# A change to a kernel

A Trainium2 kernel in Tile for eight cores. Each change is traced through the code before it is run; then its result is given, and at the end why.

## The inputs

From the reference program:

~~~python
D_MODEL = 1024
BATCH = 1
SEQ = 256
DEPTH = 2
D_MIX = D_MODEL
D_A = D_MIX // 4
H_A = 4
HD_A = D_A // H_A
CHUNK = 128
D_B = D_MIX // 2
H_B = 4
DH_B = D_B // (2 * H_B)
D_C = D_MIX // 4
G_C = 4
GD_C = D_C // G_C
POOL_WINDOWS = (2, 4, 8, 16)
D_IN = 2 * D_A + 3 * D_B + D_C
Q_BLOCK = 128
NUM_BUCKETS = 32
MAX_EXACT = NUM_BUCKETS // 2
MAX_DISTANCE = 128
D_FF = 2816
N_EXPERTS = 8
TOP_K = 2
D_FF_EXPERT = 3584
N_DENSE = (DEPTH + 1) // 2
N_MOE = DEPTH // 2
ALPHA = (2 * DEPTH) ** 0.25
BETA = (8 * DEPTH) ** -0.25
EPS = 1e-5
kernel_name = "hybrid_gmlp_diffattn_pool_moe_deepnorm"
F32 = jnp.float32
_drawn_inputs = setup_float32
def setup_float32(seed: int = 0) -> dict:
    key = jax.random.key(0)
    ks = jax.random.split(key, 24)
    nrm = lambda k, shape, sc: jax.random.normal(k, shape, F32) * sc
    return {
        "x": nrm(ks[0], (BATCH, SEQ, D_MODEL), 1.0),
        "w_in": nrm(ks[1], (DEPTH, D_MODEL, D_IN), D_MODEL ** -0.5),
        "w_out": nrm(ks[2], (DEPTH, D_MIX, D_MODEL), BETA * D_MIX ** -0.5),
        "gmlp_ws": nrm(ks[3], (DEPTH, H_A, CHUNK, CHUNK), CHUNK ** -0.5),
        "gmlp_bs": 1.0 + nrm(ks[4], (DEPTH, H_A, CHUNK), 0.02),
        "lam_q1": nrm(ks[5], (DEPTH, DH_B), 0.1),
        "lam_k1": nrm(ks[6], (DEPTH, DH_B), 0.1),
        "lam_q2": nrm(ks[7], (DEPTH, DH_B), 0.1),
        "lam_k2": nrm(ks[8], (DEPTH, DH_B), 0.1),
        "diff_subln_g": 1.0 + nrm(ks[9], (DEPTH, 2 * DH_B), 0.02),
        "rel_bias": nrm(ks[10], (NUM_BUCKETS, H_B), 0.5),
        "pool_w": nrm(ks[11], (DEPTH, G_C, GD_C, GD_C), GD_C ** -0.5),
        "pool_scale": 1.0 + nrm(ks[12], (DEPTH, D_C), 0.1),
        "ln1_g": 1.0 + nrm(ks[13], (DEPTH, D_MODEL), 0.02),
        "ln1_b": nrm(ks[14], (DEPTH, D_MODEL), 0.02),
        "ln2_g": 1.0 + nrm(ks[15], (DEPTH, D_MODEL), 0.02),
        "ln2_b": nrm(ks[16], (DEPTH, D_MODEL), 0.02),
        "ffn_w1": nrm(ks[17], (N_DENSE, D_MODEL, D_FF), D_MODEL ** -0.5),
        "ffn_w3": nrm(ks[18], (N_DENSE, D_MODEL, D_FF), D_MODEL ** -0.5),
        "ffn_w2": nrm(ks[19], (N_DENSE, D_FF, D_MODEL), BETA * D_FF ** -0.5),
        "router_w": nrm(ks[20], (N_MOE, D_MODEL, N_EXPERTS), D_MODEL ** -0.5),
        "moe_w1": nrm(ks[21], (N_MOE, N_EXPERTS, D_MODEL, D_FF_EXPERT), D_MODEL ** -0.5),
        "moe_w3": nrm(ks[22], (N_MOE, N_EXPERTS, D_MODEL, D_FF_EXPERT), D_MODEL ** -0.5),
        "moe_w2": nrm(ks[23], (N_MOE, N_EXPERTS, D_FF_EXPERT, D_MODEL), BETA * D_FF_EXPERT ** -0.5),
    }
def setup_float32(seed=0):
    import zlib
    import numpy as np
    out = dict(_drawn_inputs(seed))
    spreads = {}
    factors = {'gmlp_bs': 26.165, 'lam_q1': 2.706, 'diff_subln_g': 7.128, 'pool_scale': 3.912}
    for name, (base, spread) in spreads.items():
        noise = np.random.default_rng([zlib.crc32(name.encode()), seed]).standard_normal(out[name].shape)
        drawn = base * np.exp(spread * noise) if base else spread * noise
        out[name] = __import__('jax').numpy.asarray(drawn.astype(out[name].dtype))
    for name, factor in factors.items():
        out[name] = (out[name] * factor).astype(out[name].dtype)
    return out
def setup_inputs():
    return {k: jnp.asarray(v).astype(jnp.bfloat16) for k, v in setup_float32(0).items()}
~~~

## The kernel

This version passes the check below. Parts that the changes do not touch are left out, as marked.

~~~python
import math
import numpy as np
import ml_dtypes
from concourse import mybir, bass
BF = mybir.dt.bfloat16
F32 = mybir.dt.float32
U32 = mybir.dt.uint32
I32 = mybir.dt.int32
ACT = mybir.ActivationFunctionType
ALU = mybir.AluOpType
AX = mybir.AxisListType
ALPHA = 4.0 ** 0.25
EPS = 1e-5
NEG = -1e30
ALL8 = ("core_a", "core_b", "hbm")
HEAD = ("core_a", "core_b")
GROUPS = [list(range(8))]
PUMP = ((2, 10, 2, 9), (2,))
def input_shard_spec():
    return {
        "gmlp_ws": (None, HEAD, None, None),
        "gmlp_bs": (None, HEAD, None),
# ... lines 23 to 32 left out
def _bucket(d):
    if d < 16:
        return d
    v = 16 + int(math.log(np.float32(d) / 16) / math.log(128 / 16) * 16)
    return min(v, 31)
def _tables():
    cst = np.zeros((128, 7, 128), np.float32)
    cst[:, 0] = np.eye(128)
    cst[:, 1] = np.eye(128)[::-1]
    cst[:, 2] = 1.0 / 1024
    cst[:, 3] = 1.0 / 128
    cst[:, 4] = np.triu(np.ones((128, 128)), 1)
    cst[:, 5] = 1.0
    cst[:8, 6, 0:8] = np.triu(np.ones((8, 8)), 1)
    cst[:8, 6, 8:16] = np.triu(np.ones((8, 8)), 0)
    oh = np.zeros((2, 33, 2, 256), np.float32)
    for c in range(2):
        for j in range(256):
            d = 127 - j
            oh[c, _bucket(d) if d >= 0 else 32, 0, j] = 1
            d = 255 - j
            oh[c, _bucket(d) if c == 1 else 32, 1, j] = 1
    pm = np.zeros((8, 128, 2, 128), np.float32)
    for pid in range(8):
        h, c = divmod(pid, 2)
# ... lines 58 to 69 left out
def kernel(tc, ins, outs):
    nc = tc.nc
    out = outs[0]
    V, S, T, G, Q = nc.vector, nc.scalar, nc.tensor, nc.gpsimd, nc.sync
# ... lines 74 to 82 left out
    with st:
        wp = st.enter_context(tc.sbuf_pool(name="wp", bufs=1))
        sp = st.enter_context(tc.sbuf_pool(name="sp", bufs=1))
        EW = 7168 + 4096
        mega = wp.tile([128, 8, EW], BF, name="mega")
        def carve(e, lo, n, pat, **kw):
            return mega[:, e, lo:lo + n].rearrange(pat, **kw)
        early = [0]
        def E(shape, dt=BF):
            n = int(np.prod(shape[1:])) * (2 if dt == F32 else 1)
            lo = early[0]
            early[0] = lo + (n + 15) // 16 * 16
            assert early[0] <= EW
            a = mega[0:shape[0], 7, lo:lo + n]
            if dt == F32:
                a = a.bitcast(F32)
            names = "bcdefg"[:len(shape) - 1]
            return a.rearrange(f"p ({' '.join(names)}) -> p {' '.join(names)}", **dict(zip(names, shape[1:]))) if len(shape) > 2 else a
# ... lines 101 to 104 left out
        wo1 = wp.tile([128, 2, 1024], BF, name="wo1")
        wo = [carve(6, 7680, 2048, "p (k n) -> p k n", k=2), wo1[:]]
        cst = wp.tile([128, 7, 128], BF, name="cst")
        S.dma_start(out=cst[:], in_=cst_d[:, :, :])
        ident, anti, o1024, o128, tri, ones, tri8 = (cst[:, i, :] for i in range(7))
        rel = wp.tile([33, 1], BF, name="rel")
        V.memset(rel[32:33, :], NEG)
        S.dma_start(out=rel[0:32, :], in_=ins["rel_bias"][:, :])
        oh = E([33, 512], BF)
        S.dma_start(out=oh[:], in_=oh_d[bass.ds(cc_, 1), :, :, :].rearrange("o p a b -> (o p) (a b)"))
# ... lines 115 to 118 left out
        GRP = ((0, 128, 512), (128, 128, 1024), (448, 64, 256), (384, 64, 0), (256, 128, 1536), (512, 64, 2048))
        def load_wi(l, lo, hi):
            src = ins["w_in"][l, :, :].rearrange("(k p) n -> p k n", p=128)
            return [Q.dma_start(out=wi[l][:, :, off:off + n], in_=src[:, :, bass.ds(hh * n + base, n)]) for off, n, base in GRP[lo:hi]]
# ... lines 123 to 127 left out
        S.dma_start(out=lnrow[64:66, :], in_=ins["diff_subln_g"][:, :])
# ... lines 129 to 132 left out
        S.dma_start(out=wsn[:], in_=ins["gmlp_ws"][:, 0, :, :].rearrange("l t s -> t l s"))
        bsr = E([1, 2, 128], BF)
        G.dma_start(out=bsr[:], in_=ins["gmlp_bs"][:, :, :].rearrange("l o t -> o l t"))
        pm = E([128, 2, 128], BF)
        G.dma_start(out=pm[:], in_=pm_d[bass.ds(pid, 1), :, :, :].rearrange("o p a b -> (o p) a b"))
        pw = E([64, 2, 64], BF)
        G.dma_start(out=pw[:], in_=ins["pool_w"][:, 0, :, :].rearrange("l c d -> c l d"))
        psr = wp.tile([128, 2], BF, name="psr")
        G.dma_start(out=psr[64:128, :], in_=ins["pool_scale"][:, :].rearrange("l d -> d l"))
        def load_wo(l):
            w = ins["w_out"][l, :, :]
            held.append(Q.dma_start(out=wo[l][0:64, 0, :], in_=w[bass.ds(hh * 64, 64), :]))
            held.append(Q.dma_start(out=wo[l][64:128, 0, :], in_=w[bass.ds(hh * 64 + 768, 64), :]))
            held.append(Q.dma_start(out=wo[l][:, 1, :], in_=w[bass.ds(hh * 128 + 256, 128), :]))
# ... lines 147 to 150 left out
        held.append(Q.dma_start(out=f1, in_=ins["ffn_w1"][0, :, :].rearrange("(k p) n -> p k n", p=128)))
        held.append(Q.dma_start(out=f3, in_=ins["ffn_w3"][0, :, :].rearrange("(k p) n -> p k n", p=128)))
        held.append(Q.dma_start(out=f2[:, 0:2, :], in_=ins["ffn_w2"][0, 0:256, :].rearrange("(k p) n -> p k n", p=128)))
        held.append(Q.dma_start(out=f2[0:96, 2, :], in_=ins["ffn_w2"][0, 256:352, :]))
        rw = wp.tile([128, 8, 8], BF, name="rw")
        S.dma_start(out=rw[:], in_=ins["router_w"][0, :, :].rearrange("(k p) n -> p k n", p=128))
# ... lines 157 to 159 left out
        def pump(n, after=None):
            for i in range(min(n, len(pending))):
                d = pending.pop(0)()
                if after is not None and i < 3:
                    tc.add_manual_dep(d.ins, after.ins.name, dinfo, reason="pace")
                if len(issued) >= 3:
                    tc.add_manual_dep(d.ins, issued[-3].ins.name, dinfo, reason="pace")
                issued.append(d)
        def later(out, in_):
            pending.append(lambda: Q.dma_start(out=out, in_=in_))
        def load_moe(e):
            w13 = carve(e, 0, 7168, "p (k j n) -> p k j n", k=8, j=2)
            w2 = mega[0:112, e, 7168:EW].rearrange("p (k n) -> p k n", k=4)
            for j, n in enumerate(("moe_w1", "moe_w3")):
                src = ins[n][0, e, :, :].rearrange("(k p) n -> p k n", p=128)
                for k in range(0, 8, 4):
                    later(w13[:, k:k + 4, j, :], src[:, k:k + 4, :])
            src = ins["moe_w2"][0, e, :, :].rearrange("(k p) n -> p k n", p=112)
            for k in range(0, 4, 2):
                later(w2[:, k:k + 2, :], src[:, k:k + 2, :])
        src = ins["w_in"][1, :, :].rearrange("(k p) n -> p k n", p=128)
        for off, n, base in GRP:
            later(wi[1][:, :, off:off + n], src[:, :, bass.ds(hh * n + base, n)])
        src = ins["w_out"][1, :, :]
        later(wo[1][0:64, 0, :], src[bass.ds(hh * 64, 64), :])
        later(wo[1][64:128, 0, :], src[bass.ds(hh * 64 + 768, 64), :])
        later(wo[1][:, 1, :], src[bass.ds(hh * 128 + 256, 128), :])
        for e in range(8):
            load_moe(e)
        ps1 = ExitStack()
        pp = ps1.enter_context(tc.psum_pool(name="pp", bufs=2))
        def P(shape, dt=F32, tag="a"):
            return pp.tile(shape, dt, name=f"ps_{tag}", tag=tag)
# ... lines 193 to 196 left out
        xT = sp.tile([128, 8, 256], BF, name="xT", tag="xT")
# ... lines 198 to 203 left out
        resid = sp.tile([128, 8, 2, 16], F32, name="resid0", tag="xf")
# ... lines 205 to 207 left out
        S.copy(out=resid[:], in_=ptc[:])
# ... lines 209 to 211 left out
        V.tensor_copy(out=bvec[:], in_=pb[:])
# ... lines 213 to 216 left out
        for h in held:
            tc.add_manual_dep(h.ins, d.ins.name, mybir.DependencyInfo(mybir.DependencyClass.NoSync, mybir.DependencyReason.DATA), reason="bias first")
        epst = wp.tile([128, 1], F32, name="epst")
        V.memset(epst[:], EPS)
        def rsqrt(o, i):
            a = S.activation(o, i, ACT.Sqrt, bias=epst[0:o.shape[0]])
            V.reciprocal(o, o)
            return a
        junk = wp.tile([1, 8], F32, name="junk")
        def warm(f, x):
            S.activation(junk[0:1, 0:1], x, f, bias=epst[0:1], scale=0.0)
        lprod = E([1, 2, 128], F32)
        V.tensor_tensor(lprod[:], lamt[:, 0::2, :], lamt[:, 1::2, :], ALU.mult)
        lsum = wp.tile([1, 4], F32, name="lsum")
        V.tensor_reduce(out=lsum[:], in_=lprod[:].rearrange("o a (l d) -> o (a l) d", l=2), axis=AX.X, op=ALU.add)
        lexp = wp.tile([1, 4], F32, name="lexp")
        S.activation(lexp[:], lsum[:], ACT.Exp)
        lneg = wp.tile([1, 2], F32, name="lneg")
        warm(ACT.Gelu, lexp[0:1, 0:1])
        V.tensor_tensor(lneg[:], lexp[:, 2:4], lexp[:, 0:2], ALU.subtract)
        LI = [0.8 - 0.6 * math.exp(-0.3 * l) for l in range(2)]
# ... lines 238 to 241 left out
        nlam = wp.tile([128, 2], F32, name="nlam")
        V.tensor_copy(out=nlam[:], in_=plam[:])
        pln = P([128, 66], BF, "t")
        T.transpose(pln[:], lnrow[:], ident[0:66, 0:66])
        prm = wp.tile([128, 66], F32, name="prm")
        V.tensor_copy(out=prm[:], in_=pln[:])
        gq = wp.tile([128, 2], F32, name="gq")
# ... lines 249 to 251 left out
        psc = wp.tile([128, 2], F32, name="psc")
        V.tensor_copy(out=psc[64:128, :], in_=psr[64:128, :])
# ... lines 254 to 257 left out
        V.tensor_copy(out=wsT[:], in_=pws[:])
        for l in range(2):
            G.affine_select(out=wsT[:, l, :], in_=wsT[:, l, :], pattern=[[1, 128]], compare_op=ALU.is_ge, fill=0.0, base=0, channel_multiplier=-1)
        def allgather(src, dst, pat):
            with tc.collective(replica_groups=GROUPS, shared_outs=[dst], sems=1) as cc:
                inc = cc.remote_dma_broadcast_einops(dst, src, remote_sem=cc.sems[0], repeat=pat)
                cc.wait_inc(cc.sems[0], inc, acquire=[dst])
        def alltoall(src, dst, pat):
            with tc.collective(replica_groups=GROUPS, shared_outs=[dst], sems=1) as cc:
                inc = cc.remote_dma_broadcast_einops(dst, src, remote_sem=cc.sems[0], rearrange=pat)
                cc.wait_inc(cc.sems[0], inc, acquire=[dst])
        qz = []
        for l in range(2):
            z = E([128, 2, 128])
            G.memset(z[:], 0.0)
            qz.append(z)
        def silu(t, a):
            S.activation(t, a, ACT.Silu)
        mark = early[0]
        def mixer(l, xT, res):
            w = wi[l]
            early[0] = mark
            def projT(off, n, ntok, tag):
                p = P([n, ntok], F32, tag)
                for k in range(8):
                    T.matmul(p[:], lhsT=w[:, k, off:off + n], rhs=xT[:, k, 0:ntok], start=(k == 0), stop=(k == 7))
                return p
# ... lines 285 to 346 left out
            tc.add_manual_dep(rsqrt(mv[:, 1:2], mv[:, 1:2]).ins, ex.ins.name, mybir.DependencyInfo(mybir.DependencyClass.NoSync, mybir.DependencyReason.DATA), reason="one table load")
# ... lines 348 to 361 left out
            fo = sp.tile([128, 8, 8, 16], BF, name=f"fm{l}", tag="fo")
# ... lines 363 to 369 left out
            rc = sp.tile([128, 8, 8, 16], BF, name=f"rm{l}", tag="rc")
# ... lines 371 to 376 left out
        def lnorm(h, res, which, l):
# ... lines 378 to 388 left out
            m2 = sp.tile([128, 32], F32, name="m2", tag="m2")
            S.activation(m2[:], pst[:, 0, :], ACT.Square)
            rstd = sp.tile([128, 32], F32, name="rstd", tag="rstd")
# ... lines 392 to 402 left out
            xn = sp.tile([128, 8, 32], BF, name="xn", tag="xn")
            V.tensor_tensor(xn[:], t[:], b, ALU.add)
            xf = sp.tile([128, 8, 2, 16], F32, name="xf", tag="xf")
            G.tensor_tensor(xf[:].rearrange("p k c t -> p k (c t)"), t[:], b, ALU.add)
            return xn, xf
        def gather(xn, n):
            xA = sp.tile([128, 8, 8, 32], BF, name="xA" + n, tag="xA")
            allgather(xn[:].rearrange("p k t -> p (k t)"), xA[:].rearrange("p r k t -> p r (k t)"), "R p f -> S p R f")
            return xA
        def reduce_partials(fo):
            rc = sp.tile([128, 8, 256], BF, name="fr", tag="rc")
            alltoall(fo[:].rearrange("p s k t -> p s (k t)"), rc[:], "R p S t -> S p R t")
            pr = P([128, 8, 2, 16], F32, "a")
            for k in range(8):
                mm = T.matmul(pr[:].rearrange("p k c t -> p (k c t)"), lhsT=ident, rhs=rc[:, k, :], start=(k == 0), stop=(k == 7))
            pump(PUMP[0][2], mm)
            return pr
        xn, res = mixer(0, xT, resid)
        x1 = gather(xn, "a")
        hT = sp.tile([128, 3, 256], BF, name="hT", tag="hT")
        for f in range(3):
# ... lines 424 to 430 left out
            th = sp.tile([128, 256], F32, name="th", tag="th")
# ... lines 432 to 434 left out
        fo = sp.tile([128, 8, 8, 32], BF, name="fo", tag="fo")
# ... lines 436 to 446 left out
        xT1 = sp.tile([128, 8, 256], BF, name="xT1", tag="xT")
        x25 = x2[:].rearrange("p r k (c t) -> p k r c t", c=2)
        cp = V.tensor_copy(out=xT1[:, :, 0:128].rearrange("p k (r t) -> p k r t", r=8), in_=x25[:, :, :, bass.ds(cc_, 1), :].rearrange("p k r o t -> p k r (o t)"))
        S.copy(out=xT1[:, :, 128:256].rearrange("p k (r t) -> p k r t", r=8), in_=x25[:, :, :, bass.ds(1 - cc_, 1), :].rearrange("p k r o t -> p k r (o t)"))
        pump(PUMP[0][3], cp)
        xn, res = mixer(1, xT1, res)
        xg = gather(xn, "c")
        x3 = sp.tile([128, 8, 256], BF, name="x3", tag="xT")
        cp = V.tensor_copy(out=x3[:, 0:5, :].rearrange("p k (r t) -> p k r t", r=8), in_=xg[:, :, 0:5, :].rearrange("p r k t -> p k r t"))
        S.copy(out=x3[:, 5:8, :].rearrange("p k (r t) -> p k r t", r=8), in_=xg[:, :, 5:8, :].rearrange("p r k t -> p k r t"))
        pump(99, cp)
        iot = wp.tile([128, 128], F32, name="iot")
        G.iota(iot[:], pattern=[[1, 128]], base=0, channel_multiplier=0, allow_small_or_imprecise_dtypes=True)
# ... lines 460 to 463 left out
        lg = sp.tile([128, 2, 8], F32, name="lg")
        V.tensor_copy(out=lg[:], in_=plg[:])
        xn3 = sp.tile([128, 2, 8, 128], BF, name="xn3", tag="rc")
# ... lines 467 to 472 left out
        m8 = sp.tile([128, 2, 8], F32, name="m8")
        ix = sp.tile([128, 2, 8], U32, name="ix")
        for b in range(2):
            V.max(m8[:, b, :], lg[:, b, :])
            V.max_index(ix[:, b, :], m8[:, b, :], lg[:, b, :])
        ixf = sp.tile([128, 2, 2], F32, name="ixf")
        V.tensor_copy(out=ixf[:], in_=ix[:, :, 0:2])
        i8 = iot[:, 0:8].rearrange("p (o n) -> p o n", o=1).to_broadcast([128, 2, 8])
        e12 = sp.tile([128, 2, 2, 8], F32, name="e12")
        for j in range(2):
            V.tensor_tensor(e12[:, j, :, :], i8, ixf[:, :, j:j + 1].to_broadcast([128, 2, 8]), ALU.is_equal)
        sel = sp.tile([128, 2, 8], BF, name="sel")
        V.tensor_tensor(sel[:], e12[:, 0, :, :], e12[:, 1, :, :], ALU.add)
        ppos = P([128, 2, 8], F32, "a")
        T.matmul(ppos[:, 0, :], lhsT=tri, rhs=sel[:, 0, :], start=True, stop=True)
        T.matmul(ppos[:, 1, :], lhsT=ones, rhs=sel[:, 0, :], start=True, stop=False)
        T.matmul(ppos[:, 1, :], lhsT=tri, rhs=sel[:, 1, :], start=False, stop=True)
        pos = sp.tile([128, 2, 8], F32, name="pos")
        V.tensor_scalar(pos[:], sel[:], -1000.0, 1000.0, ALU.mult, ALU.add)
        V.tensor_tensor(pos[:], pos[:], ppos[:], ALU.add)
        OH = sp.tile([128, 2, 2, 8, 64], BF, name="OH", tag="fo")
        i64 = iot[:, 0:64].rearrange("p (o n) -> p o n", o=1).to_broadcast([128, 8, 64])
        for b in range(2):
            V.tensor_tensor(OH[:, 0, b, :, :], i64, pos[:, b, :].rearrange("p (e o) -> p e o", o=1).to_broadcast([128, 8, 64]), ALU.is_equal)
        dd = sp.tile([128, 2, 1], F32, name="dd")
        V.tensor_tensor(dd[:], m8[:, :, 1:2], m8[:, :, 0:1], ALU.subtract)
        S.activation(dd[:], dd[:], ACT.Exp)
        warm(ACT.Silu, dd[0:1, 0:1, 0])
        gg = sp.tile([128, 2, 2], F32, name="gg")
        V.tensor_scalar(gg[:, :, 0:1], dd[:], 1.0, None, ALU.add)
        V.reciprocal(gg[:, :, 0:1], gg[:, :, 0:1])
        V.tensor_tensor(gg[:, :, 1:2], dd[:], gg[:, :, 0:1], ALU.mult)
        gat = sp.tile([128, 2, 8], F32, name="gat")
        g2 = sp.tile([128, 2, 8], F32, name="g2t")
        G.tensor_tensor(gat[:], e12[:, 0, :, :], gg[:, :, 0:1].to_broadcast([128, 2, 8]), ALU.mult)
        G.tensor_tensor(g2[:], e12[:, 1, :, :], gg[:, :, 1:2].to_broadcast([128, 2, 8]), ALU.mult)
        G.tensor_tensor(gat[:], gat[:], g2[:], ALU.add)
        for b in range(2):
            G.tensor_tensor(OH[:, 1, b, :, :], OH[:, 0, b, :, :], gat[:, b, :].rearrange("p (e o) -> p e o", o=1).to_broadcast([128, 8, 64]), ALU.mult)
        pct = P([8, 1], F32, "a")
        for b in range(2):
            T.matmul(pct[:], lhsT=sel[:, b, :], rhs=ones[:, 0:1], start=(b == 0), stop=(b == 1))
        ov = sp.tile([8, 2], F32, name="ov")
        V.tensor_scalar(ov[:, 0:1], pct[:], 64.5, None, ALU.is_ge)
        V.tensor_scalar(ov[:, 1:2], pct[:], 192.5, None, ALU.is_ge)
        ovr = sp.tile([8, 128], BF, name="ovr")
        V.tensor_tensor(ovr[:], ov[:, 0:1].to_broadcast([8, 128]), ov[:, 1:2].to_broadcast([8, 128]), ALU.add)
        pO = P([128, 16], F32, "a")
        T.matmul(pO[:], lhsT=ovr[:], rhs=tri8[0:8, 0:16], start=True, stop=True)
        off = sp.tile([128, 16], F32, name="off")
        V.tensor_copy(out=off[:], in_=pO[:])
        eb = sp.tile([1, 8, 8], F32, name="eb")
        V.tensor_tensor(eb[:], off[0:1, 8:16].rearrange("p (o n) -> p o n", o=1).to_broadcast([1, 8, 8]), iot[0:1, 0:8].rearrange("p (n o) -> p n o", o=1).to_broadcast([1, 8, 8]), ALU.is_le)
        ebs = sp.tile([1, 8], F32, name="ebs")
        V.tensor_reduce(out=ebs[:], in_=eb[:], axis=AX.X, op=ALU.add)
        V.tensor_scalar(ebs[:], ebs[:], 7.0, None, ALU.min)
        ebi = sp.tile([1, 9], I32, name="ebi")
        V.tensor_copy(out=ebi[:, 0:8], in_=ebs[:])
        V.tensor_copy(out=ebi[:, 8:9], in_=off[0:1, 15:16])
        val = sp.tile([128, 2, 8], F32, name="val")
        V.tensor_scalar(val[:], pos[:], 64.0, -4096.0, ALU.is_lt, ALU.mult)
        V.tensor_tensor(val[:], val[:], pos[:], ALU.add)
        V.tensor_scalar(off[:, 0:8], off[:, 0:8], 128.0, -64.0, ALU.mult, ALU.add)
        V.tensor_tensor(val[:], val[:], off[:, 0:8].rearrange("p (o n) -> p o n", o=1).to_broadcast([128, 2, 8]), ALU.add)
        idx = sp.tile([128, 2, 2], F32, name="idx")
        for j in range(2):
            V.tensor_tensor(e12[:, j, :, :], e12[:, j, :, :], val[:], ALU.mult)
        V.tensor_reduce(out=idx[:], in_=e12[:], axis=AX.X, op=ALU.add)
        ps1.close()
        NS = 3
        NO = 7
        ereg = [nc.values_load(ebi[:, j:j + 1], engines=[mybir.EngineType.PE], min_val=0, max_val=7, skip_runtime_bounds_check_because="clamped to 0..7 above") for j in range(NO)]
        nov = nc.values_load(ebi[:, 8:9], min_val=0, max_val=7, skip_runtime_bounds_check_because="512 assignments fill at most 7 overflow blocks")
        with tc.psum_pool(name="pacc", bufs=1) as pacc, tc.psum_pool(name="pab", bufs=1) as pabp, tc.psum_pool(name="pt", bufs=2) as ptp:
            acc = [pacc.tile([128, 2, 256], F32, name=f"acc{j}") for j in range(4)]
            xgb = sp.tile([128, 2, 8, 128], BF, name="xgb", tag="xA")
            mbuf = sp.tile([128, 2048], BF, name="mbuf", tag="xT")
            gtb = sp.tile([128, 3, 256], BF, name="gtb")
            turn = [0]
            def slots(j):
                oo = mbuf[:, 1536:2048].rearrange("p (i b s) -> p i b s", i=2, b=2)
                o2 = mbuf[:, 1024:1280].rearrange("p (b s) -> p b s", b=2)
                for b in range(2):
                    V.tensor_scalar(oo[:, 1, b, :], iot[:], idx[:, 0, b:b + 1], -128.0 * j, ALU.subtract, ALU.is_equal)
                    V.tensor_scalar(o2[:, b, :], iot[:], idx[:, 1, b:b + 1], -128.0 * j, ALU.subtract, ALU.is_equal)
                V.tensor_tensor(oo[:, 0, :, :], oo[:, 1, :, :], o2[:], ALU.add)
                for b in range(2):
                    V.tensor_scalar(o2[:, b, :], o2[:, b, :], gg[:, b, 1:2], None, ALU.mult)
                    V.scalar_tensor_tensor(oo[:, 1, b, :], oo[:, 1, b, :], gg[:, b, 0:1], o2[:, b, :], ALU.mult, ALU.add)
                return [oo[:, 0, b, :] for b in range(2)], [oo[:, 1, b, :] for b in range(2)]
            def fetch(oh, ohg):
                xg = xgb[:, turn[0] % 2, :, :]
                for half in range(2):
                    pt = ptp.tile([128, 4, 128], F32, name="pg", tag="t")
                    for kk in range(4):
                        for b in range(2):
                            T.matmul(pt[:, kk, :], lhsT=xn3[:, b, half * 4 + kk, :], rhs=oh[b], start=(b == 0), stop=(b == 1))
                    (S.copy if half else V.tensor_copy)(out=xg[:, half * 4:half * 4 + 4, :], in_=pt[:])
                gt = gtb[:, turn[0] % 3, :]
                turn[0] += 1
                pt = ptp.tile([128, 2, 128], BF, name="pgt", tag="t")
                for b in range(2):
                    T.transpose(pt[:, b, :], ohg[b], ident)
                V.tensor_copy(out=gt, in_=pt[:].rearrange("p b t -> p (b t)"))
                return xg, gt
            def up(xg, ws):
                pa = pabp.tile([128, 2, 512], F32, name="pa", tag="pa")
                for k in range(8):
                    for j in range(2):
                        for w, s0, n in ws:
                            T.matmul(pa[s0:s0 + n, j, 0:448], lhsT=xg[:, k, s0:s0 + n], rhs=w(k, j), start=(k == 0), stop=(k == 7), skip_group_check=True)
                th = sp.tile([128, 448], F32, name="th2", tag="th")
                silu(th[:], pa[:, 0, 0:448])
                h = sp.tile([128, 448], BF, name="h", tag="h")
                V.tensor_tensor(h[:], th[:], pa[:, 1, 0:448], ALU.mult)
                return h
            def flip(h):
                pt = ptp.tile([112, 4, 128], BF, name="pht", tag="t")
                for f in range(4):
                    T.transpose(pt[:, f, :], h[:, f * 112:f * 112 + 112], ident)
                ht = sp.tile([112, 4, 128], BF, name="ht", tag="hT")
                S.copy(out=ht[:], in_=pt[:])
                return ht
            def down(ht, ws):
                y = mbuf[:, 0:1024]
                for half in range(2):
                    py = ptp.tile([128, 512], F32, name="py", tag="t")
                    for f in range(4):
                        for w, s0, n in ws:
                            T.matmul(py[s0:s0 + n, :], lhsT=ht[:, f, s0:s0 + n], rhs=w(f, half), start=(f == 0), stop=(f == 3), skip_group_check=True)
                    (V.tensor_copy if half else S.copy)(out=y[:, half * 512:half * 512 + 512], in_=py[:])
                return y
            def combine(y, gt, first=False, last=False):
                for j in range(8):
                    T.matmul(acc[j // 2][:, j % 2, :], lhsT=y[:, j * 128:j * 128 + 128], rhs=gt, start=(first and j % 2 == 0), stop=(last and j % 2 == 1), skip_group_check=True)
            def stat_up(p):
                return [((lambda k, j, e=2 * p + i: mega[:, e, k * 896 + j * 448:k * 896 + j * 448 + 448]), 64 * i, 64) for i in range(2)]
            def stat_dn(p):
                return [((lambda f, half, e=2 * p + i: mega[0:112, e, 7168 + f * 1024 + half * 512:7168 + f * 1024 + half * 512 + 512]), 64 * i, 64) for i in range(2)]
            def ov_up(j):
                return [((lambda k, jj: mega[:, bass.ds(ereg[j], 1), k * 896 + jj * 448:k * 896 + jj * 448 + 448].rearrange("p o n -> p (o n)")), 0, 128)]
            def ov_dn(j):
                return [((lambda f, half: mega[0:112, bass.ds(ereg[j], 1), 7168 + f * 1024 + half * 512:7168 + f * 1024 + half * 512 + 512].rearrange("p o n -> p (o n)")), 0, 128)]
            items = []
            for p in range(4):
                items.append((lambda p=p: ([OH[:, 0, b, 2 * p:2 * p + 2, :].rearrange("p e s -> p (e s)") for b in range(2)], [OH[:, 1, b, 2 * p:2 * p + 2, :].rearrange("p e s -> p (e s)") for b in range(2)]), stat_up(p), stat_dn(p)))
            for j in range(NS):
                items.append((lambda j=j: slots(j), ov_up(j), ov_dn(j)))
            prev = None
            with tc.manual_schedule(engines={mybir.EngineType.PE}):
                cur = fetch(*items[0][0]())
                for i, (oh, wu, wd) in enumerate(items):
                    h = up(cur[0], wu)
                    gt = cur[1]
                    if i + 1 < len(items):
                        cur = fetch(*items[i + 1][0]())
                    if prev is not None:
                        y = down(prev[0], prev[2])
                    ht = flip(h)
                    if prev is not None:
                        combine(y, prev[1], first=(i == 1))
                    prev = (ht, gt, wd)
                combine(down(prev[0], prev[2]), prev[1])
            def rest(j):
                with tc.If(nov > j, preferred_fallthrough_block=False):
                    xg, gt = fetch(*slots(j))
                    combine(down(flip(up(xg, ov_up(j))), ov_dn(j)), gt)
                    if j + 1 < NO:
                        rest(j + 1)
            rest(NS)
            warm(ACT.Sqrt, acc[0][0:1, 0, 0:1])
            fo = sp.tile([128, 8, 8, 32], BF, name="fo2", tag="fo")
            for j in range(4):
                (V.tensor_copy if j % 2 else S.copy)(out=fo[:, :, j * 2:j * 2 + 2, :], in_=acc[j][:].rearrange("p k (s t) -> p s k t", s=8))
        ps2 = ExitStack()
        pp = ps2.enter_context(tc.psum_pool(name="pp2", bufs=2))
        pr = reduce_partials(fo)
        xn, _ = lnorm(pr[:], res, 2, 1)
        pt = P([32, 8, 128], BF, "t")
        for k in range(8):
            T.transpose(pt[:, k, :], xn[:, k, :], ident)
        xo = sp.tile([32, 1024], BF, name="xo", tag="rc")
        S.copy(out=xo[:], in_=pt[:].rearrange("p k n -> p (k n)"))
# ... lines 656 to 661 left out
~~~

## The check

Each version is built for the chip and then run in the instruction-level simulator with its race detector on. The run must end, and the outputs must be finite and agree with the reference within bounds. A version can fail by a data race, a semaphore race, a deadlock, NaN or inf, wrong values, a read of memory that it has not written, or a refusal by the build. The simulator fills memory that was never written with NaN and refuses most reads of bytes that still belong to an earlier tile. Tile gives a tile its slot at its first write; tiles of one tag take their slots in the order in which the code first writes them, while other ready work may be reordered; a deadlock over slots is found when the kernel is built.

## Change 1, to the kernel above

~~~diff
--- before.py
+++ after.py
@@ -44,7 +44,7 @@
     cst[:, 4] = np.triu(np.ones((128, 128)), 1)
     cst[:, 5] = 1.0
     cst[:8, 6, 0:8] = np.triu(np.ones((8, 8)), 1)
-    cst[:8, 6, 8:16] = np.triu(np.ones((8, 8)), 0)
+    cst[:8, 6, 8:16] = np.eye(8)
     oh = np.zeros((2, 33, 2, 256), np.float32)
     for c in range(2):
         for j in range(256):
@@ -169,14 +169,15 @@
             pending.append(lambda: Q.dma_start(out=out, in_=in_))
         def load_moe(e):
             w13 = carve(e, 0, 7168, "p (k j n) -> p k j n", k=8, j=2)
-            w2 = mega[0:112, e, 7168:EW].rearrange("p (k n) -> p k n", k=4)
             for j, n in enumerate(("moe_w1", "moe_w3")):
                 src = ins[n][0, e, :, :].rearrange("(k p) n -> p k n", p=128)
                 for k in range(0, 8, 4):
                     later(w13[:, k:k + 4, j, :], src[:, k:k + 4, :])
-            src = ins["moe_w2"][0, e, :, :].rearrange("(k p) n -> p k n", p=112)
-            for k in range(0, 4, 2):
-                later(w2[:, k:k + 2, :], src[:, k:k + 2, :])
+            w2 = mega[:, e, 7168:EW].rearrange("p (k n) -> p k n", k=4)
+            later(w2[64:128, 0, :], ins["moe_w2"][0, e, 0:64, :])
+            src = ins["moe_w2"][0, e, 64:448, :].rearrange("(k p) n -> p k n", p=128)
+            later(w2[:, 1:3, :], src[:, 0:2, :])
+            later(w2[:, 3, :], src[:, 2, :])
         src = ins["w_in"][1, :, :].rearrange("(k p) n -> p k n", p=128)
         for off, n, base in GRP:
             later(wi[1][:, :, off:off + n], src[:, :, bass.ds(hh * n + base, n)])
@@ -454,9 +455,9 @@
         x3 = sp.tile([128, 8, 256], BF, name="x3", tag="xT")
         cp = V.tensor_copy(out=x3[:, 0:5, :].rearrange("p k (r t) -> p k r t", r=8), in_=xg[:, :, 0:5, :].rearrange("p r k t -> p k r t"))
         S.copy(out=x3[:, 5:8, :].rearrange("p k (r t) -> p k r t", r=8), in_=xg[:, :, 5:8, :].rearrange("p r k t -> p k r t"))
+        for e in range(8):
+            G.memset(mega[0:64, e, 7168:8192], 0.0)
         pump(99, cp)
-        iot = wp.tile([128, 128], F32, name="iot")
-        G.iota(iot[:], pattern=[[1, 128]], base=0, channel_multiplier=0, allow_small_or_imprecise_dtypes=True)
         plg = P([128, 2, 8], F32, "a")
         for b in range(2):
             for k in range(8):
@@ -477,7 +478,9 @@
             V.max_index(ix[:, b, :], m8[:, b, :], lg[:, b, :])
         ixf = sp.tile([128, 2, 2], F32, name="ixf")
         V.tensor_copy(out=ixf[:], in_=ix[:, :, 0:2])
-        i8 = iot[:, 0:8].rearrange("p (o n) -> p o n", o=1).to_broadcast([128, 2, 8])
+        io256 = wp.tile([128, 256], BF, name="io256")
+        G.iota(io256[:], pattern=[[1, 256]], base=0, channel_multiplier=0, allow_small_or_imprecise_dtypes=True)
+        i8 = io256[:, 0:8].rearrange("p (o n) -> p o n", o=1).to_broadcast([128, 2, 8])
         e12 = sp.tile([128, 2, 2, 8], F32, name="e12")
         for j in range(2):
             V.tensor_tensor(e12[:, j, :, :], i8, ixf[:, :, j:j + 1].to_broadcast([128, 2, 8]), ALU.is_equal)
@@ -490,157 +493,137 @@
         pos = sp.tile([128, 2, 8], F32, name="pos")
         V.tensor_scalar(pos[:], sel[:], -1000.0, 1000.0, ALU.mult, ALU.add)
         V.tensor_tensor(pos[:], pos[:], ppos[:], ALU.add)
-        OH = sp.tile([128, 2, 2, 8, 64], BF, name="OH", tag="fo")
-        i64 = iot[:, 0:64].rearrange("p (o n) -> p o n", o=1).to_broadcast([128, 8, 64])
+        pct = P([8, 1], F32, "a")
         for b in range(2):
-            V.tensor_tensor(OH[:, 0, b, :, :], i64, pos[:, b, :].rearrange("p (e o) -> p e o", o=1).to_broadcast([128, 8, 64]), ALU.is_equal)
+            T.matmul(pct[:], lhsT=sel[:, b, :], rhs=ones[:, 0:1], start=(b == 0), stop=(b == 1))
+        ctr = sp.tile([8, 128], BF, name="ctr")
+        V.tensor_copy(out=ctr[:], in_=pct[:].to_broadcast([8, 128]))
+        pO = P([128, 16], F32, "a")
+        T.matmul(pO[:], lhsT=ctr[:], rhs=tri8[0:8, 0:16], start=True, stop=True)
+        ebi = sp.tile([1, 16], I32, name="ebi")
+        V.tensor_copy(out=ebi[:, 0:8], in_=pO[0:1, 0:8])
+        V.tensor_scalar(ebi[:, 8:16], pO[0:1, 8:16], 1.0, None, ALU.max)
+        off = sp.tile([128, 8], F32, name="off")
+        V.tensor_copy(out=off[:], in_=pO[:, 0:8])
         dd = sp.tile([128, 2, 1], F32, name="dd")
         V.tensor_tensor(dd[:], m8[:, :, 1:2], m8[:, :, 0:1], ALU.subtract)
         S.activation(dd[:], dd[:], ACT.Exp)
         warm(ACT.Silu, dd[0:1, 0:1, 0])
         gg = sp.tile([128, 2, 2], F32, name="gg")
-        V.tensor_scalar(gg[:, :, 0:1], dd[:], 1.0, None, ALU.add)
+        G.tensor_scalar(gg[:, :, 0:1], dd[:], 1.0, None, ALU.add)
         V.reciprocal(gg[:, :, 0:1], gg[:, :, 0:1])
-        V.tensor_tensor(gg[:, :, 1:2], dd[:], gg[:, :, 0:1], ALU.mult)
-        gat = sp.tile([128, 2, 8], F32, name="gat")
-        g2 = sp.tile([128, 2, 8], F32, name="g2t")
-        G.tensor_tensor(gat[:], e12[:, 0, :, :], gg[:, :, 0:1].to_broadcast([128, 2, 8]), ALU.mult)
-        G.tensor_tensor(g2[:], e12[:, 1, :, :], gg[:, :, 1:2].to_broadcast([128, 2, 8]), ALU.mult)
-        G.tensor_tensor(gat[:], gat[:], g2[:], ALU.add)
-        for b in range(2):
-            G.tensor_tensor(OH[:, 1, b, :, :], OH[:, 0, b, :, :], gat[:, b, :].rearrange("p (e o) -> p e o", o=1).to_broadcast([128, 8, 64]), ALU.mult)
-        pct = P([8, 1], F32, "a")
-        for b in range(2):
-            T.matmul(pct[:], lhsT=sel[:, b, :], rhs=ones[:, 0:1], start=(b == 0), stop=(b == 1))
-        ov = sp.tile([8, 2], F32, name="ov")
-        V.tensor_scalar(ov[:, 0:1], pct[:], 64.5, None, ALU.is_ge)
-        V.tensor_scalar(ov[:, 1:2], pct[:], 192.5, None, ALU.is_ge)
-        ovr = sp.tile([8, 128], BF, name="ovr")
-        V.tensor_tensor(ovr[:], ov[:, 0:1].to_broadcast([8, 128]), ov[:, 1:2].to_broadcast([8, 128]), ALU.add)
-        pO = P([128, 16], F32, "a")
-        T.matmul(pO[:], lhsT=ovr[:], rhs=tri8[0:8, 0:16], start=True, stop=True)
-        off = sp.tile([128, 16], F32, name="off")
-        V.tensor_copy(out=off[:], in_=pO[:])
-        eb = sp.tile([1, 8, 8], F32, name="eb")
-        V.tensor_tensor(eb[:], off[0:1, 8:16].rearrange("p (o n) -> p o n", o=1).to_broadcast([1, 8, 8]), iot[0:1, 0:8].rearrange("p (n o) -> p n o", o=1).to_broadcast([1, 8, 8]), ALU.is_le)
-        ebs = sp.tile([1, 8], F32, name="ebs")
-        V.tensor_reduce(out=ebs[:], in_=eb[:], axis=AX.X, op=ALU.add)
-        V.tensor_scalar(ebs[:], ebs[:], 7.0, None, ALU.min)
-        ebi = sp.tile([1, 9], I32, name="ebi")
-        V.tensor_copy(out=ebi[:, 0:8], in_=ebs[:])
-        V.tensor_copy(out=ebi[:, 8:9], in_=off[0:1, 15:16])
+        G.tensor_tensor(gg[:, :, 1:2], dd[:], gg[:, :, 0:1], ALU.mult)
         val = sp.tile([128, 2, 8], F32, name="val")
-        V.tensor_scalar(val[:], pos[:], 64.0, -4096.0, ALU.is_lt, ALU.mult)
-        V.tensor_tensor(val[:], val[:], pos[:], ALU.add)
-        V.tensor_scalar(off[:, 0:8], off[:, 0:8], 128.0, -64.0, ALU.mult, ALU.add)
-        V.tensor_tensor(val[:], val[:], off[:, 0:8].rearrange("p (o n) -> p o n", o=1).to_broadcast([128, 2, 8]), ALU.add)
+        G.tensor_tensor(val[:], pos[:], off[:].rearrange("p (o n) -> p o n", o=1).to_broadcast([128, 2, 8]), ALU.add)
         idx = sp.tile([128, 2, 2], F32, name="idx")
         for j in range(2):
-            V.tensor_tensor(e12[:, j, :, :], e12[:, j, :, :], val[:], ALU.mult)
+            G.tensor_tensor(e12[:, j, :, :], e12[:, j, :, :], val[:], ALU.mult)
         V.tensor_reduce(out=idx[:], in_=e12[:], axis=AX.X, op=ALU.add)
+        PEe, ACe, DVe = mybir.EngineType.PE, mybir.EngineType.Activation, mybir.EngineType.DVE
+        why = "counts of 256 tokens and their exclusive sums"
+        _, cnt = nc.values_load_multi_w_load_instructions(ebi[:, 8:16], engines=[PEe, ACe, DVe], min_val=1, max_val=256, skip_runtime_bounds_check_because=why)
+        _, ofs = nc.values_load_multi_w_load_instructions(ebi[:, 0:8], engines=[ACe, DVe], min_val=0, max_val=512, skip_runtime_bounds_check_because=why)
         ps1.close()
-        NS = 3
-        NO = 7
-        ereg = [nc.values_load(ebi[:, j:j + 1], engines=[mybir.EngineType.PE], min_val=0, max_val=7, skip_runtime_bounds_check_because="clamped to 0..7 above") for j in range(NO)]
-        nov = nc.values_load(ebi[:, 8:9], min_val=0, max_val=7, skip_runtime_bounds_check_because="512 assignments fill at most 7 overflow blocks")
-        with tc.psum_pool(name="pacc", bufs=1) as pacc, tc.psum_pool(name="pab", bufs=1) as pabp, tc.psum_pool(name="pt", bufs=2) as ptp:
+        def shapes(eng, base, lst):
+            regs = [eng.shape_register(base + i) for i in range(len(lst))]
+            eng.move_shape(regs, lst)
+            return regs
+        sPE, sA, sV = [], [], []
+        for e in range(8):
+            sPE.append(shapes(T, e, [[(1, cnt[e])]])[0])
+            sA.append(shapes(S, 2 * e, [[(1, cnt[e]), (256, 2)], [(1, cnt[e])]]))
+            sV.append(shapes(V, e, [[(1, cnt[e]), (256, 2)]]))
+        yT = mega[:, 0, 0:6144].rearrange("p (d s) -> p d s", d=8)
+        ohg = mega[:, 0, 6144:7168].rearrange("p (b s) -> p b s", b=2)
+        gtb = mega[:, 1, 0:1024].rearrange("p (q t) -> p q t", q=4)
+        yN = mega[:, 1, 1024:3072].rearrange("p (i n) -> p i n", i=2)
+        o2 = mega[:, 1, 3072:4096].rearrange("p (b s) -> p b s", b=2)
+        xgb = [sp.tile([128, 8, 256], BF, name=f"xg{i}", tag=t) for i, t in enumerate(("xT", "xA"))]
+        hb = sp.tile([128, 2, 4, 256], BF, name="hb", tag="fo")
+        V.memset(hb[0:64, :, 0, :], 0.0)
+        th = sp.tile([128, 4, 256], BF, name="th2", tag="hT")
+        G.memset(th[:], 0.0)
+        with tc.psum_pool(name="pu", bufs=1) as pup, tc.psum_pool(name="pg", bufs=2) as pgp, tc.psum_pool(name="pd", bufs=1) as pdp:
+            pas = [pup.tile([128, 2, 256], F32, name=f"pa{i}") for i in range(3)]
+            pys = [pdp.tile([128, 2, 256], F32, name=f"py{i}") for i in range(3)]
+            for p in pas + pys:
+                T.matmul(p[:].rearrange("p a b -> p (a b)"), lhsT=ident, rhs=xn3[:, 0, 0:4, :].rearrange("p k n -> p (k n)"), start=True, stop=True)
+            nu, nd = [0], [0]
+            def fetch(e):
+                oh = sp.tile([128, 2, 256], BF, name="ohe", tag="ohe", bufs=2)
+                for b in range(2):
+                    V.tensor_scalar(oh[:, b, :], io256[:], pos[:, b, e:e + 1], None, ALU.is_equal)
+                xg = xgb[e % 2]
+                for q in range(4):
+                    pt = pgp.tile([128, 2, 256], F32, name="pgx", tag="g")
+                    for kk in range(2):
+                        for b in range(2):
+                            T.matmul(pt[:, kk, :].shape_from_register(sPE[e]), lhsT=xn3[:, b, 2 * q + kk, :], rhs=oh[:, b, :].shape_from_register(sPE[e]), start=(b == 0), stop=(b == 1))
+                    if q % 2:
+                        S.activation(xg[:, 2 * q:2 * q + 2, :].shape_from_register(sA[e][0]), pt[:].shape_from_register(sA[e][0]), ACT.Copy)
+                    else:
+                        V.tensor_copy(out=xg[:, 2 * q:2 * q + 2, :].shape_from_register(sV[e][0]), in_=pt[:].shape_from_register(sV[e][0]))
+            def up(e):
+                x = xgb[e % 2]
+                for g in range(4):
+                    pa = pas[nu[0] % 3]
+                    nu[0] += 1
+                    for c in (2 * g, 2 * g + 1)[:2 if g < 3 else 1]:
+                        for k in range(8):
+                            lo = k * 896 + c * 128
+                            T.matmul(pa[:, c % 2, :].shape_from_register(sPE[e]), lhsT=mega[:, e, lo:lo + 128], rhs=x[:, k, :].shape_from_register(sPE[e]), start=(k == 0), stop=(k == 7))
+                    for c in (2 * g, 2 * g + 1)[:2 if g < 3 else 1]:
+                        for half in range(2 if c < 3 else (1 if c == 3 else 0)):
+                            S.activation(th[64 - 64 * half:128 - 64 * half, c + half, :].shape_from_register(sA[e][1]), pa[64 * half:64 * half + 64, c % 2, :].shape_from_register(sA[e][1]), ACT.Silu)
+                        lo = 64 if c == 3 else 0
+                        if c >= 3:
+                            V.tensor_tensor(hb[lo:128, e % 2, c - 3, :], th[lo:128, c - 3, :], pa[lo:128, c % 2, :], ALU.mult)
+            def down(e):
+                for q in range(4):
+                    py = pys[nd[0] % 3]
+                    nd[0] += 1
+                    for i in range(2):
+                        for f in range(4):
+                            lo = 7168 + f * 1024 + (2 * q + i) * 128
+                            T.matmul(py[:, i, :].shape_from_register(sPE[e]), lhsT=mega[:, e, lo:lo + 128], rhs=hb[:, e % 2, f, :].shape_from_register(sPE[e]), start=(f == 0), stop=(f == 3))
+                    dst = yT[:, 2 * q:2 * q + 2, bass.ds(ofs[e], 256)]
+                    if q % 2:
+                        S.copy(out=dst, in_=py[:])
+                    else:
+                        V.tensor_copy(out=dst, in_=py[:])
+            with tc.manual_schedule(engines={PEe}):
+                fetch(0)
+                for e in range(8):
+                    up(e)
+                    if e < 7:
+                        fetch(e + 1)
+                    down(e)
+            warm(ACT.Sqrt, hb[0:1, 0, 0, 0:1])
+            io = io256[:, 0:128]
+            for b in range(2):
+                for q in range(4):
+                    sl = slice(q * 128, q * 128 + 128)
+                    V.tensor_scalar(ohg[:, b, sl], io, idx[:, 0, b:b + 1], -128.0 * q, ALU.subtract, ALU.is_equal)
+                    V.tensor_scalar(o2[:, b, sl], io, idx[:, 1, b:b + 1], -128.0 * q, ALU.subtract, ALU.is_equal)
+                V.tensor_scalar(o2[:, b, :], o2[:, b, :], gg[:, b, 1:2], None, ALU.mult)
+                V.scalar_tensor_tensor(ohg[:, b, :], ohg[:, b, :], gg[:, b, 0:1], o2[:, b, :], ALU.mult, ALU.add)
+            for q2 in range(2):
+                pt = pgp.tile([128, 2, 2, 128], BF, name="pgt", tag="g")
+                for qq in range(2):
+                    for b in range(2):
+                        T.transpose(pt[:, qq, b, :], ohg[:, b, (2 * q2 + qq) * 128:(2 * q2 + qq + 1) * 128], ident)
+                V.tensor_copy(out=gtb[:, 2 * q2:2 * q2 + 2, :], in_=pt[:].rearrange("p q b t -> p q (b t)"))
+        with tc.psum_pool(name="pacc", bufs=1) as pacc, tc.psum_pool(name="ptr", bufs=2) as ptr:
             acc = [pacc.tile([128, 2, 256], F32, name=f"acc{j}") for j in range(4)]
-            xgb = sp.tile([128, 2, 8, 128], BF, name="xgb", tag="xA")
-            mbuf = sp.tile([128, 2048], BF, name="mbuf", tag="xT")
-            gtb = sp.tile([128, 3, 256], BF, name="gtb")
-            turn = [0]
-            def slots(j):
-                oo = mbuf[:, 1536:2048].rearrange("p (i b s) -> p i b s", i=2, b=2)
-                o2 = mbuf[:, 1024:1280].rearrange("p (b s) -> p b s", b=2)
-                for b in range(2):
-                    V.tensor_scalar(oo[:, 1, b, :], iot[:], idx[:, 0, b:b + 1], -128.0 * j, ALU.subtract, ALU.is_equal)
-                    V.tensor_scalar(o2[:, b, :], iot[:], idx[:, 1, b:b + 1], -128.0 * j, ALU.subtract, ALU.is_equal)
-                V.tensor_tensor(oo[:, 0, :, :], oo[:, 1, :, :], o2[:], ALU.add)
-                for b in range(2):
-                    V.tensor_scalar(o2[:, b, :], o2[:, b, :], gg[:, b, 1:2], None, ALU.mult)
-                    V.scalar_tensor_tensor(oo[:, 1, b, :], oo[:, 1, b, :], gg[:, b, 0:1], o2[:, b, :], ALU.mult, ALU.add)
-                return [oo[:, 0, b, :] for b in range(2)], [oo[:, 1, b, :] for b in range(2)]
-            def fetch(oh, ohg):
-                xg = xgb[:, turn[0] % 2, :, :]
-                for half in range(2):
-                    pt = ptp.tile([128, 4, 128], F32, name="pg", tag="t")
-                    for kk in range(4):
-                        for b in range(2):
-                            T.matmul(pt[:, kk, :], lhsT=xn3[:, b, half * 4 + kk, :], rhs=oh[b], start=(b == 0), stop=(b == 1))
-                    (S.copy if half else V.tensor_copy)(out=xg[:, half * 4:half * 4 + 4, :], in_=pt[:])
-                gt = gtb[:, turn[0] % 3, :]
-                turn[0] += 1
-                pt = ptp.tile([128, 2, 128], BF, name="pgt", tag="t")
-                for b in range(2):
-                    T.transpose(pt[:, b, :], ohg[b], ident)
-                V.tensor_copy(out=gt, in_=pt[:].rearrange("p b t -> p (b t)"))
-                return xg, gt
-            def up(xg, ws):
-                pa = pabp.tile([128, 2, 512], F32, name="pa", tag="pa")
-                for k in range(8):
-                    for j in range(2):
-                        for w, s0, n in ws:
-                            T.matmul(pa[s0:s0 + n, j, 0:448], lhsT=xg[:, k, s0:s0 + n], rhs=w(k, j), start=(k == 0), stop=(k == 7), skip_group_check=True)
-                th = sp.tile([128, 448], F32, name="th2", tag="th")
-                silu(th[:], pa[:, 0, 0:448])
-                h = sp.tile([128, 448], BF, name="h", tag="h")
-                V.tensor_tensor(h[:], th[:], pa[:, 1, 0:448], ALU.mult)
-                return h
-            def flip(h):
-                pt = ptp.tile([112, 4, 128], BF, name="pht", tag="t")
-                for f in range(4):
-                    T.transpose(pt[:, f, :], h[:, f * 112:f * 112 + 112], ident)
-                ht = sp.tile([112, 4, 128], BF, name="ht", tag="hT")
-                S.copy(out=ht[:], in_=pt[:])
-                return ht
-            def down(ht, ws):
-                y = mbuf[:, 0:1024]
-                for half in range(2):
-                    py = ptp.tile([128, 512], F32, name="py", tag="t")
-                    for f in range(4):
-                        for w, s0, n in ws:
-                            T.matmul(py[s0:s0 + n, :], lhsT=ht[:, f, s0:s0 + n], rhs=w(f, half), start=(f == 0), stop=(f == 3), skip_group_check=True)
-                    (V.tensor_copy if half else S.copy)(out=y[:, half * 512:half * 512 + 512], in_=py[:])
-                return y
-            def combine(y, gt, first=False, last=False):
+            for q in range(4):
+                pt = ptr.tile([128, 8, 128], BF, name="pyt", tag="t")
+                for d in range(8):
+                    T.transpose(pt[:, d, :], yT[:, d, q * 128:q * 128 + 128], ident)
+                y = yN[:, q % 2, :]
+                S.copy(out=y[:, 0:512], in_=pt[:, 0:4, :].rearrange("p d n -> p (d n)"))
+                V.tensor_copy(out=y[:, 512:1024], in_=pt[:, 4:8, :].rearrange("p d n -> p (d n)"))
                 for j in range(8):
-                    T.matmul(acc[j // 2][:, j % 2, :], lhsT=y[:, j * 128:j * 128 + 128], rhs=gt, start=(first and j % 2 == 0), stop=(last and j % 2 == 1), skip_group_check=True)
-            def stat_up(p):
-                return [((lambda k, j, e=2 * p + i: mega[:, e, k * 896 + j * 448:k * 896 + j * 448 + 448]), 64 * i, 64) for i in range(2)]
-            def stat_dn(p):
-                return [((lambda f, half, e=2 * p + i: mega[0:112, e, 7168 + f * 1024 + half * 512:7168 + f * 1024 + half * 512 + 512]), 64 * i, 64) for i in range(2)]
-            def ov_up(j):
-                return [((lambda k, jj: mega[:, bass.ds(ereg[j], 1), k * 896 + jj * 448:k * 896 + jj * 448 + 448].rearrange("p o n -> p (o n)")), 0, 128)]
-            def ov_dn(j):
-                return [((lambda f, half: mega[0:112, bass.ds(ereg[j], 1), 7168 + f * 1024 + half * 512:7168 + f * 1024 + half * 512 + 512].rearrange("p o n -> p (o n)")), 0, 128)]
-            items = []
-            for p in range(4):
-                items.append((lambda p=p: ([OH[:, 0, b, 2 * p:2 * p + 2, :].rearrange("p e s -> p (e s)") for b in range(2)], [OH[:, 1, b, 2 * p:2 * p + 2, :].rearrange("p e s -> p (e s)") for b in range(2)]), stat_up(p), stat_dn(p)))
-            for j in range(NS):
-                items.append((lambda j=j: slots(j), ov_up(j), ov_dn(j)))
-            prev = None
-            with tc.manual_schedule(engines={mybir.EngineType.PE}):
-                cur = fetch(*items[0][0]())
-                for i, (oh, wu, wd) in enumerate(items):
-                    h = up(cur[0], wu)
-                    gt = cur[1]
-                    if i + 1 < len(items):
-                        cur = fetch(*items[i + 1][0]())
-                    if prev is not None:
-                        y = down(prev[0], prev[2])
-                    ht = flip(h)
-                    if prev is not None:
-                        combine(y, prev[1], first=(i == 1))
-                    prev = (ht, gt, wd)
-                combine(down(prev[0], prev[2]), prev[1])
-            def rest(j):
-                with tc.If(nov > j, preferred_fallthrough_block=False):
-                    xg, gt = fetch(*slots(j))
-                    combine(down(flip(up(xg, ov_up(j))), ov_dn(j)), gt)
-                    if j + 1 < NO:
-                        rest(j + 1)
-            rest(NS)
-            warm(ACT.Sqrt, acc[0][0:1, 0, 0:1])
+                    T.matmul(acc[j // 2][:, j % 2, :], lhsT=y[:, j * 128:j * 128 + 128], rhs=gtb[:, q, :], start=(q == 0 and j % 2 == 0), stop=(q == 3 and j % 2 == 1), skip_group_check=True)
             fo = sp.tile([128, 8, 8, 32], BF, name="fo2", tag="fo")
             for j in range(4):
                 (V.tensor_copy if j % 2 else S.copy)(out=fo[:, :, j * 2:j * 2 + 2, :], in_=acc[j][:].rearrange("p k (s t) -> p s k t", s=8))
~~~

### Trace

1. Hunks in order.
   - `_tables`: `cst[:8, 6, 8:16]` goes from an inclusive triangle to the identity.
   - `load_moe`: w2 is laid out as 3.5 chunks of 128 rows; each expert makes seven DMAs instead of six.
   - After `x3`: eight G memsets of `mega[0:64, e, 7168:8192]`; `iot` is removed.
   - Routing: `io256` and `ctr` (both BF) are new; `OH`, `gat` and the overflow code go; `ebi`, `off` change shape; some work moves to G.
   - Registers: `cnt` on PE, ACT, DVE; `ofs` on ACT, DVE; shape registers on T, S, V.
   - Expert loop: new `fetch`, `up`, `down` over `xgb` (tags xT, xA), `hb` (fo), `th` (hT), `ohe`; PSUM pools pu, pg, pd; `yT`, `ohg`, `gtb`, `yN`, `o2` lie inside `mega[:, 0:2]`.
   - Tail: gate transposes, then pacc and ptr with accumulation over four 128-slot blocks.

2. Identity columns. `T.matmul(pO[:], lhsT=ctr[:], rhs=tri8[0:8, 0:16])` gives, in columns 0:8, the sum of counts k < n, and in 8:16 the counts. `ctr` is BF, and a count is at most 256, which BF holds exactly. So `ebi[:, 0:8]` holds offsets 0..512 and `ebi[:, 8:16]` counts of at least 1. Every row of `pO` is equal, so `off` has the offsets on all partitions.

3. Does the w2 layout match the hidden rows? The weights per k are 896 columns: gate 0..447, then up 0..447. `up` takes seven chunks.
   - c=0: gate 0..63 to `th[64:128, 0]`, gate 64..127 to `th[0:64, 1]`.
   - c=2: gate 256..319 to `th[64:128, 2]`, gate 320..383 to `th[0:64, 3]`.
   - c=3: partitions 0:64 are gate 384..447, to `th[64:128, 3]`; partitions 64:128 are up 0..63, multiplied with `th[64:128, 0]`, which is gate 0..63.
   - c=4: up 64..191 against `th[:, 1]`, gate 64..191. c=6: up 320..447 against `th[:, 3]`.
   
   So `hb` chunk 0, rows 64:128, is hidden 0..63, and chunk f≥1 starts at 64+128(f-1). `w2[64:128, 0, :]` loads rows 0..63 and the remaining 384 rows fill chunks 1..3. The rows agree.

4. Are the unused halves finite? Down contracts all 128 partitions in chunk 0. `V.memset(hb[0:64, :, 0, :], 0.0)` covers both turns of `hb`, and the G memsets cover weights 0:64 of columns 7168..8191. The vector write at c=3 starts at 64 and leaves the zeros alone.

5. Could those G memsets wipe loaded weights? The earlier pumps total 2+10+2+9+2 = 25 if each listed count is used once. Nine are layer-one entries, leaving 16 expert DMAs: experts 0 and 1 whole and two of expert 2. Their w2 writes touch partitions 64:128 of chunk 0 or chunks 1..3, disjoint from the memset. Mixer parameters aliased in `mega` are all views of one tile, so later writes follow their reads. Some carving lines are left out, but formerly 16 loads also covered experts 0, 1 and more of 2.

6. Tokens and positions. `pos` is the exclusive rank plus 1000 for an unselected token, and `io256` runs 0..255, exact in BF. For a rank of 255 the comparison still finds column 255. `val = pos + off`; multiplied by the one-hot `e12` and summed it gives the global slot, 0..511. The G instructions read only SBUF (`pos`, `off`, `dd`, `gg`, `e12`, `val`); `pO` and `pct` are read by V. No engine rule is broken.

7. Stale columns beyond the count. Take cnt=40. Gather matmuls write 40 columns, and the copies with strides (1, 256) read and write those 40 in both rows. `up` reads 40. But `V.tensor_tensor(hb[lo:128, ...], th[lo:128, ...], pa[lo:128, ...])` reads all 256 columns of `pa`. Who wrote the other 216? `for p in pas + pys:` runs a full 512-column identity matmul into each bank first. A later `start` clears written-bits over the bank but keeps the data readable, as the Trainium skill's PSUM page states. `th` is zeroed by `G.memset(th[:], 0.0)`. The products are finite and `down` reads only 40 columns of them.

8. Two groups share each `pa` bank. The k loop is inside the c loop, so c=2g finishes k=7 before c=2g+1 starts; clearing bits then hurts nothing. The same holds for `i` in `down` and `kk` in `fetch`.

9. Bank reuse: `pas` turns 0,1,2,0 for expert 0, 1,2,0,1 for expert 1, and expert 7 begins at 28 % 3 = 1. These are fixed tiles, so reuse is ordered by tracked accesses, not slots. S and V both read a `pa` bank (c=3), and Tile serialises two engines on one bank. PSUM banks: 3 + 2 + 3 = 8, each tile at most 2048 bytes; afterwards 4 + 2. Both fit.

10. Writes of `yT`. `dst = yT[:, 2 * q:2 * q + 2, bass.ds(ofs[e], 256)]` reaches at most 512 + 256 = 768, the exact width. Counts sum to 512. Expert 0 with 40 tokens writes 0..255, of which 40..255 is junk; expert 1 starts at 40 and overwrites. An empty expert writes junk at its offset and the next begins there. If expert 7 is empty, its junk begins at 512, outside what is read. Tile tracks the write after write, so the order over equal rows is the program's.

11. Does `yT` destroy weights in use? It covers `mega[:, 0, 0:6144]`, read by `up(0)`, which precedes `down(0)` both in the PE order and by tracked dependency. `down(0)` reads from column 7168 on. `ohg` (6144:7168) and the views in expert 1 below 4096 overwrite up-weights only; the vector writes wait for those readers.

12. Slots and deadlock. xT: `x3` then `xg0`; xA: `xg` then `xg1`; fo: `hb` then `fo2`; rc: `xn3` then the all-to-all buffer. Each predecessor's last read precedes the successor's first write, `xn3` last being read in `fetch(7)`. PE order is fetch(0), up(0), fetch(1), down(0), ..., up(7), down(7); the pg ring of two is drained by S and V work needing no later PE instruction, and the `ohe` ring of two by the matmuls of an earlier `fetch`. No cycle appears.

13. Space. Added per partition: ohe 2048, hT +512, ctr 256, about 28 in `ebi`. Removed: gtb 1536, h 896, th -768, and about 700 of small tiles. `io256` at 512 bytes replaces `iot` at 512. The total falls.

14. Combine now sits outside `manual_schedule`. Can the odd j at q=0 run before the even one clears its bank? Both read the same half of `y`, share one accumulator bank, and keep queue order there. The even j clears, the odd one overwrites, q=1..3 accumulate. Block q of `yT` meets `gtb[:, q, :]`, whose gate test `io - idx == -128q` selects slot 128q+io. Indices match.

15. Operands: ScalarE moves 0:64 to 64:128 and back at quadrant starts; V's two inputs in `hb` share a start. Every register used on an engine is loaded there. Shape-register tracking by the builder is one thing the Trainium skill does not say.

16. Forecast: no fault found. The riskiest access is the full-width `pa` and `py` read after register-length matmuls, closed by the six identity matmuls; next is the overlapping `yT` write, closed by ascending expert order and width 768. A pass is expected.

Verdict before the run: it passes the check (chance of passing: 77 in 100).

### Result

The version passed the check.

## Why change 1 passed

A near version read memory that it had not written, or went out of bounds:

~~~text
concourse.bass_interp.WorkerFailure: Worker process crashed during simulation: 1 (exit code 1), 2 (exit code 1), 3 (exit code 1), 4 (exit code 1), 5 (exit code 1), 6 (exit code 1), 7 (exit code 1), 8 (exit code 1)
Worker 1 raised RuntimeError: Attempt to read data for sbuf tensor th2_1150 (id: 70) accessed memory that's potentially conflicting with
- hT_424 (line 423, id: 30)
(The other workers' errors are in this exception's `raised`, and on stderr.)
~~~

From that version to this one:

~~~diff
--- before.py
+++ after.py
@@ -542,5 +542,12 @@
         hb = sp.tile([128, 2, 4, 256], BF, name="hb", tag="fo")
         V.memset(hb[0:64, :, 0, :], 0.0)
-        with tc.psum_pool(name="pu", bufs=3) as pup, tc.psum_pool(name="pg", bufs=2) as pgp, tc.psum_pool(name="pd", bufs=3) as pdp:
+        th = sp.tile([128, 4, 256], BF, name="th2", tag="hT")
+        G.memset(th[:], 0.0)
+        with tc.psum_pool(name="pu", bufs=1) as pup, tc.psum_pool(name="pg", bufs=2) as pgp, tc.psum_pool(name="pd", bufs=1) as pdp:
+            pas = [pup.tile([128, 2, 256], F32, name=f"pa{i}") for i in range(3)]
+            pys = [pdp.tile([128, 2, 256], F32, name=f"py{i}") for i in range(3)]
+            for p in pas + pys:
+                T.matmul(p[:].rearrange("p a b -> p (a b)"), lhsT=ident, rhs=xn3[:, 0, 0:4, :].rearrange("p k n -> p (k n)"), start=True, stop=True)
+            nu, nd = [0], [0]
             def fetch(e):
                 oh = sp.tile([128, 2, 256], BF, name="ohe", tag="ohe", bufs=2)
@@ -559,7 +566,7 @@
             def up(e):
                 x = xgb[e % 2]
-                th = sp.tile([128, 4, 256], BF, name="th2", tag="hT")
                 for g in range(4):
-                    pa = pup.tile([128, 2, 256], F32, name="pa", tag="u")
+                    pa = pas[nu[0] % 3]
+                    nu[0] += 1
                     for c in (2 * g, 2 * g + 1)[:2 if g < 3 else 1]:
                         for k in range(8):
@@ -574,5 +581,6 @@
             def down(e):
                 for q in range(4):
-                    py = pdp.tile([128, 2, 256], F32, name="py", tag="d")
+                    py = pys[nd[0] % 3]
+                    nd[0] += 1
                     for i in range(2):
                         for f in range(4):
~~~

The weak spot is a read wider than its write. For expert `e`, the Silu activations write `th` through `shape_from_register(sA[e][1])`, so only `cnt[e]` columns. `V.tensor_tensor(hb[lo:128, e % 2, c - 3, :], th[lo:128, c - 3, :], pa[lo:128, c % 2, :], ALU.mult)` then reads all 256 columns.

In the near version `up` made a new `th2` tile per expert under tag `hT`, with no fill. Columns past the count still held bytes of the earlier `hT` tile, and the message names that pair: `th2_1150` conflicting with `hT_424`. The multiply is the only instruction in `up` that reads `th`, so it is the read that was refused.

Here `th` is made once and `G.memset(th[:], 0.0)` writes every column. A later expert finds zeros or an earlier expert's finite values. The same shape of fault in `pa` is closed by the fixed `pas` tiles and one full 512-column identity matmul into each bank; later `start` flags clear written-bits but keep data, as the Trainium skill states. `down` reads only the counted columns of `hb`, so the leftovers never enter a sum.

The deciding rule, no read of another tile's bytes, comes from the message and the stated check. How the near version would behave on a chip was not run.

The trace in hindsight. The forecast was right. Step 7 decided it: it set the counted writes against the 256-column read, and named both the `th` memset and the identity matmuls. The near version's message confirms the `th` half; its `pa` half was not shown by any message. Step 5's pump count rested on left-out calls, step 14's order on TensorE queue order, and step 15 left the builder's tracking of shape registers open. The pass shows only that none of the three did harm in the simulator; it does not show the pump count itself.

To carry over. When writes shrink to a runtime count but a later instruction still reads the full width, check that every remaining column was written under that same tile before the first read, and that a tile allocated afresh each trip is also filled each trip.
